# Four-layer trunk of feed-forward, convolution, attention and spatial gating blocks

A Trainium2 kernel in Tile, and a series of changes to it. Each change is traced through the code, then its result is given.

Two streams, one per 128 rows of x, are Python generators that `advance` steps in turn, with stream 0 a few steps ahead; `later` queues work for a later turn. `Weights` loads raw weight units over the sync queue, and each unit is split into an `F32R` high part `hi` and a remainder `lo`, so that a matrix product is three matmuls into a PSUM bank. In feed-forward blocks after the first, the chunks in `SEVENS` run in a side lane, which forms the 2 x 2 block product of both streams with seven products and sums its raw weight blocks in place in four rotating one-slot buffers. Hidden activations are turned through DRAM by `Turned`: a write, a later read, then a split for the down product. Dependencies follow the traced order of accesses to each tile, and a tile waits for a slot of its tag until every access to the slot's earlier holder is done.

## The inputs

The reference program's inputs, by name, type and shape:

~~~text
x: float32 [1, 256, 1024]
positions: int32 [1, 256]
norm_g: float32 [4, 3, 1024]
ffn_gate: float32 [4, 2, 1024, 2816]
ffn_up: float32 [4, 2, 1024, 2816]
ffn_down: float32 [4, 2, 2816, 1024]
conv_w_in: float32 [2, 1024, 3072]
conv_k: float32 [2, 3, 1024]
conv_w_out: float32 [2, 1024, 1024]
mla_w_a: float32 [1, 1024, 416]
mla_q_norm: float32 [1, 256]
mla_w_uq: float32 [1, 256, 1536]
mla_kv_norm: float32 [1, 128]
mla_w_ukv: float32 [1, 128, 2048]
mla_q_gain: float32 [1, 96]
mla_k_gain: float32 [1, 96]
mla_w_o: float32 [1, 1024, 1024]
sg_w_in: float32 [1, 1024, 2048]
sg_v_norm: float32 [1, 1024]
sg_w_s: float32 [1, 8, 128, 128]
sg_b: float32 [1, 8, 128]
sg_w_out: float32 [1, 1024, 1024]
~~~

## The kernel

This version passes the check below. Parts that the changes do not touch are left out, as marked.

~~~python
import math
from collections import deque
from contextlib import ExitStack
from fractions import Fraction
import numpy as np
import concourse.bass as bass
import concourse.tile as tile
from concourse import bass_utils, mybir
from concourse._compat import with_exitstack
from concourse.masks import make_identity
F32 = mybir.dt.float32
F32R = mybir.dt.float32r
BF16 = mybir.dt.bfloat16
I32 = mybir.dt.int32
AF = mybir.ActivationFunctionType
ALU = mybir.AluOpType
AX = mybir.AxisListType
PSUM = bass.MemoryType.PSUM
DRAM = bass.MemoryType.DRAM
ET = mybir.EngineType
P = 128
D = 1024
SEQ = 256
NT = SEQ // P
NK = D // P
DFF = 2816
EPS = 1e-6
DEPTH = 4
HEADS = 16
QL, KVL = 256, 128
NOPE, ROPE, VH = 64, 32, 64
QH = NOPE + ROPE
GROUPS = 8
MASKED = -(2.0 ** 100)
UNIT = 1024
N_UNITS = 9
N_RAW = 6
N_SLOTS = 29
N_BIG = 4
N_DRAM = 5
AHEAD = 4
CHAIN_AHEAD = 3
LAG = 4
CLOSE_AT, CLOSE_LAG = 10, 1
H_READ, H_TAKE, SEVENS_READ = 7, 2, 4
SEVENS, RATE = (3, 4), 1.25
SEVENS_TAIL = 10
DOWN_TAIL, OUT_TAIL = 12, 4
X_TURN, X_WRITE, X_READ, X_TAKE = 2, 1, 3, 12
IDLE_FIRST, IDLE_DMA, IDLE_PE, IDLE_MLA = 1, 2, 2, 4
K_POOL, K_SUM, K_SCALE, K_TURN, Q_ROPE, Q_TURN, Q_SUM, Q_WAIT = 2, 2, 3, 2, 1, 3, 3, 3
Q_POOL, R_POOL = 2, 0
S_TURN, PV, O_TURN, O_WAIT = (5, 4), 2, 2, (3, 3)
T0_PACE = 2
C_TURN, C_WAIT = 2, 0
U_WAIT = (4, 0)
WARM = (4, 3)
MANUAL = {ET.PE, ET.Activation, ET.DVE, ET.Pool, ET.SP}
FF_CHUNKS = [(c, min(512, DFF - c)) for c in range(0, DFF, 512)]
class Blank:
    def __getattr__(self, _):
        return self
    def __call__(self, *_, **__):
        return self
    def __getitem__(self, _):
        return self
class Weights:
    def __init__(self, nc, raw_pool, pool, matrices, order):
        self.nc, self.raw_pool, self.pool, self.matrices = nc, raw_pool, pool, matrices
        self.rehearsed = order is None
        self.order = order or []
        self.index = {key: n for n, key in enumerate(self.order)}
        self.made = []
        self.half_made = []
        self.loaded = []
        self.held = 0
        self.wanted = 0
    def load(self, upto):
        while len(self.loaded) < min(upto, len(self.order)):
            m, k, n, c0, width, _ = self.order[len(self.loaded)]
            view = self.matrices[m[0]][m[1:]].rearrange("(kt p) n -> p kt n", p=P)[:, k : k + n, c0 : c0 + width]
            raw = self.raw_pool.tile([P, n, width], F32, tag="raw", name=f"raw{len(self.loaded)}")
            self.nc.sync.dma_start(out=raw, in_=view)
            self.loaded.append(raw)
    def make(self):
        u = len(self.made)
        if u == len(self.order):
            return
        _, _, n, _, width, _ = self.order[u]
        self.load(u + 1)
        hi = self.pool.tile([P, n, width], F32R, tag="whi", name=f"whi{u}")
        lo = self.pool.tile([P, n, width], F32R, tag="wlo", name=f"wlo{u}")
        for part in self.parts(u, n):
            self.nc.scalar.activation(hi[:, part], self.loaded[u][:, part], AF.Copy)
        self.made.append((hi, lo, n))
        self.half_made.append((hi, lo, self.loaded[u], u + 1 + N_RAW, self.parts(u, n)))
    def parts(self, u, n):
        return [slice(k, k + 1) for k in range(n)] if u < 2 else [slice(0, n)]
    def complete(self):
        for hi, lo, src, upto, parts in self.half_made:
            for part in parts:
                self.nc.vector.tensor_tensor(out=lo[:, part], in0=src[:, part], in1=hi[:, part].bitcast(F32), op=ALU.subtract)
            self.wanted = max(self.wanted, upto)
        self.half_made.clear()
        self.hold(0)
    def hold(self, by):
        self.held += by
        if not self.held:
            self.load(self.wanted)
    def get(self, key, ahead):
        if self.rehearsed:
            if key not in self.index:
                self.index[key] = len(self.order)
                self.order.append(key)
            return Blank(), Blank(), key[2]
        u = self.index[key]
        for _ in range(2):
            if len(self.made) < min(len(self.order), u + ahead):
                self.make()
        return self.made[u]
@with_exitstack
def trunk(ctx: ExitStack, tc: tile.TileContext, x, positions, norm_g, ffn_gate, ffn_up, ffn_down,
          conv_w_in, conv_k, conv_w_out, mla_w_a, mla_q_norm, mla_w_uq, mla_kv_norm, mla_w_ukv,
          mla_q_gain, mla_k_gain, mla_w_o, sg_w_in, sg_v_norm, sg_w_s, sg_b, sg_w_out, out):
    const = ctx.enter_context(tc.tile_pool(name="const", bufs=1))
    raw_pool = ctx.enter_context(tc.tile_pool(name="raw", bufs=N_RAW))
    sevens_pool = ctx.enter_context(tc.tile_pool(name="sevens", bufs=1))
    w_pool = ctx.enter_context(tc.tile_pool(name="w", bufs=N_UNITS))
    slots = ctx.enter_context(tc.tile_pool(name="slots", bufs=N_SLOTS))
    bigs = ctx.enter_context(tc.tile_pool(name="bigs", bufs=N_BIG))
    small = ctx.enter_context(tc.tile_pool(name="small", bufs=8))
    dram = ctx.enter_context(tc.tile_pool(name="dram", bufs=N_DRAM, space=DRAM))
    banks = ctx.enter_context(tc.tile_pool(name="banks", bufs=8, space=PSUM))
# ... lines 134 to 139 left out
def program(nc, pools, order, x, positions, norm_g, ffn_gate, ffn_up, ffn_down,
# ... lines 141 to 144 left out
    def name(tag):
        ids[0] += 1
        return f"{tag}_{ids[0]}"
    def slot(shape, dtype=F32):
        return slots.tile(shape, dtype, tag="s", name=name("s"))
    def big(shape):
        return bigs.tile(shape, F32, tag="big", name=name("big"))
    def acc():
        return banks.tile([P, 512], F32, tag="bank", name=name("acc"))
    def trp():
        return banks.tile([P, 4, P], F32, tag="bank", name=name("tr"))
    def tiny(n, tag, bufs=4):
        return small.tile([P, n], F32, tag=tag, name=name(tag), bufs=bufs)
    def fixed(shape, tag, dtype=F32):
        return const.tile(shape, dtype, tag=tag, name=tag)
    turn = [0]
    put_off = []
    def later(turns, fn):
        ids[0] += 1
        put_off.append((turn[0] + turns, ids[0], fn))
    def run_due():
        due = sorted(p for p in put_off if p[0] <= turn[0])
        for p in due:
            put_off.remove(p)
        for p in due:
            p[2]()
    matrices = {
        "gate": ffn_gate, "up": ffn_up, "down": ffn_down, "conv_in": conv_w_in, "conv_out": conv_w_out, "w_a": mla_w_a,
        "w_ukv": mla_w_ukv, "w_uq": mla_w_uq, "w_o": mla_w_o, "sg_in": sg_w_in, "sg_out": sg_w_out}
    W = Weights(nc, raw_pool, w_pool, matrices, order)
    in_chain = [False] * NT
    pause = [0] * NT
    lag = [LAG]
    lanes = []
    credit = [0.0]
    own = [0] * NT
    def unit(t, m, k, n, c0, width, ahead=AHEAD):
        copy = 0
        if own[t]:
            own[t] -= 1
            copy = 1
        return W.get((m, k, n, c0, width, copy), min(ahead, AHEAD if not any(in_chain) else CHAIN_AHEAD))
    xs = [fixed([P, D], f"x{t}") for t in range(NT)]
    ident = fixed([P, P], "ident")
    ident_r = fixed([P, P], "ident_r", F32R)
    neg_half = fixed([P, 4], "neg_half")
    half = fixed([P, 1], "half")
    causal_r = fixed([P, P], "causal_r", F32R)
    n_rows = [DEPTH * 3 * NK, 2 * 3 * NK + GROUPS + QL // P + KVL // P + 2]
    C_CONV, C_SGB, C_QN, C_KVN, C_QG, C_KG = 0, 48, 56, 58, 59, 60
    columns = [fixed([P, n], f"columns{i}") for i, n in enumerate(n_rows)]
    rows = [slot([P, P]) for _ in range(2)]
    def make_columns(n):
        tr = trp()
        nc.tensor.transpose(tr[:, 0, : n_rows[n]], rows[n][: n_rows[n]], ident[: n_rows[n], : n_rows[n]])
        nc.vector.tensor_copy(out=columns[n], in_=tr[:, 0, : n_rows[n]])
    def column(at, n=1):
        return columns[1][:, at : at + n]
    def start():
        nc.sync.dma_start(out=xs[0][:, : D // 2], in_=x[0, :P, : D // 2])
        nc.scalar.dma_start(out=rows[0][: n_rows[0]], in_=norm_g.rearrange("i j (k p) -> (i j k) p", p=P))
        nc.sync.dma_start(out=xs[0][:, D // 2 :], in_=x[0, :P, D // 2 :])
        W.load(2)
        for t in range(1, NT):
            nc.sync.dma_start(out=xs[t], in_=x[0, t * P : (t + 1) * P, :])
        if order is not None:
            make_identity(nc, ident)
        nc.gpsimd.memset(neg_half, -0.5)
        nc.gpsimd.memset(half, 0.5)
        nc.vector.tensor_copy(out=ident_r, in_=ident)
        warm = acc()
        scrap = tiny(1, "scrap", 1)
        def warm_up(n):
            for _ in range(n):
                nc.tensor.matmul(warm, lhsT=ident_r, rhs=ident_r.unsqueeze(1).broadcast_to([P, 4, P]), start=True, stop=True)
        warm_up(WARM[0])
        later(3, lambda: warm_up(WARM[1]))
        later(4, lambda: nc.vector.tensor_copy(out=scrap, in_=warm[:, :1]))
        make_columns(0)
        for n in range(2, 5):
            later(n, W.make)
        nc.gpsimd.memset(rows[1], 0.0)
        at = 0
        for src in (conv_k.rearrange("a w (k p) -> (a w k) p", p=P), sg_b[0], mla_q_norm.rearrange("o (k p) -> (o k) p", p=P),
                    mla_kv_norm, mla_q_gain, mla_k_gain):
            nc.gpsimd.dma_start(out=rows[1][at : at + src.shape[0], : src.shape[1]], in_=src)
            at += src.shape[0]
        later(40, lambda: make_columns(1))
        causal = slot([P, P])
        nc.gpsimd.memset(causal, 0.0)
        nc.gpsimd.affine_select(out=causal, in_=causal, compare_op=ALU.is_ge, fill=MASKED, base=0,
                                pattern=[[-1, P]], channel_multiplier=1)
        later(41, lambda: nc.vector.tensor_copy(out=causal_r, in_=causal))
    def split(src, shape):
        hi, lo = slot(shape, F32R), slot(shape, F32R)
        nc.scalar.activation(hi, src, AF.Copy)
        nc.vector.tensor_tensor(out=lo, in0=src, in1=hi.bitcast(F32), op=ALU.subtract)
        return hi, lo
    def transposed(parts):
        tr = trp()
        for n, part in enumerate(parts):
            nc.tensor.transpose(tr[: part.shape[-1], n, :], part, ident)
        return tr
    def lhs_of(src, n):
        tr = transposed([src[:, k * P : (k + 1) * P] for k in range(n)])
        return split(tr[:, :n, :], [P, n, P])
    class Turned:
        def __init__(self, z, n):
            self.n = n
            self.d = dram.tile([4, 32, 4, n, 32], F32, tag="turn", name=name("turn"))
            later(1, lambda: nc.sync.dma_start(out=self.d.rearrange("i a j k b -> (i a) j k b"), in_=z))
        def read(self):
            self.y = (big if self.n > 4 else slot)([P, 4, self.n, 32])
            for j in range(4):
                nc.sync.dma_start(out=self.y[32 * j : 32 * j + 32], in_=self.d[:, :, j].rearrange("i a k b -> a i k b"))
        def take(self, k):
            m = min(4, self.n - k)
            hi, lo = slot([P, m, P], F32R), slot([P, m, P], F32R)
            src = self.y[:, :, k : k + m].rearrange("p i k b -> p k i b")
            nc.scalar.activation(hi.rearrange("p k (i b) -> p k i b", b=32), src, AF.Copy)
            nc.vector.tensor_tensor(out=lo.rearrange("p k (i b) -> p k i b", b=32), in0=src,
                                    in1=hi.bitcast(F32).rearrange("p k (i b) -> p k i b", b=32), op=ALU.subtract)
            return hi, lo
    def products(banks, a, k, w, wk, cols, first, last):
        ah, al, wh, wl = a[0], a[1], w[0], w[1]
        for ps, c in zip(banks, cols):
            nc.tensor.matmul(ps, lhsT=ah[:, k, :], rhs=wh[:, wk, c], start=first, stop=False)
            nc.tensor.matmul(ps, lhsT=ah[:, k, :], rhs=wl[:, wk, c], start=False, stop=False)
        for ps, c in zip(banks, cols):
            nc.tensor.matmul(ps, lhsT=al[:, k, :], rhs=wh[:, wk, c], start=False, stop=last)
    def linear(t, a, m, c0, width, n_kt, ps=None, k0=0, k1=None):
        ps = ps or acc()
        k = k0
# ... lines 278 to 284 left out
        return ps
    def linear_group(t, a, parts, width, n_kt):
        ps = [acc() for _ in parts]
        for k0 in range(0, n_kt, n_kt // 2):
# ... lines 289 to 293 left out
    def rows_into_x(t, a, m, ks, tail, factor, then):
# ... lines 295 to 314 left out
        in_chain[t] = True
    def power(src, bias, scale, width, tag):
        m = tiny(width, "ms")
        nc.gpsimd.tensor_scalar(m, src, scale, bias, op0=ALU.mult, op1=ALU.add)
        r = tiny(width, tag)
        nc.gpsimd.tensor_tensor(out=r, in0=m, in1=neg_half[:, :width], op=ALU.pow)
        return r
# ... lines 322 to 324 left out
    def square_sum(src):
        ss = tiny(1, "ss", 8)
        junk = slot([P, src.shape[-1]], BF16)
        nc.scalar.activation(junk, src, AF.Square, accum_out=ss)
        return ss
    def square_x(t, h):
        sums_of_x[t][h] = square_sum(x_half(t, h))
# ... lines 332 to 339 left out
    def x_half(t, h):
        return xs[t][:, h * 512 : (h + 1) * 512]
    def residual(t, ps, h, factor):
        part = x_half(t, h)
        if factor == 1.0:
            nc.vector.tensor_tensor(out=part, in0=ps, in1=part, op=ALU.add)
        else:
            nc.vector.scalar_tensor_tensor(out=part, in0=ps, scalar=factor, in1=part, op0=ALU.mult, op1=ALU.add)
    def gain_at(i, which, h):
        g0 = (i * 3 + which) * NK + 4 * h
        return columns[0][:, g0 : g0 + 4]
    def prepare_x(t, h, turns, i, which, halves_by_dma, evened):
# ... lines 352 to 354 left out
        def take(y):
            xg = slot([P, 4, P])
            for k in range(4):
                nc.scalar.activation(xg[:, k, :].rearrange("p (i b) -> p i b", b=32), y[:, :, k], AF.Copy, scale=g[:, k : k + 1])
            lhs[t][h] = split(xg, [P, 4, P]) + (xg,)
        later(1, lambda: square_x(t, h))
# ... lines 361 to 363 left out
        if halves_by_dma[h]:
            turn_half(src, take, turns)
        else:
            later(X_TURN, lambda: turn_by_pe(t, h, g, src))
    def turn_half(src, take, turns):
        z = slot([P, 4, 4, 32])
        nc.vector.transpose(z.rearrange("p j k b -> p k j b"), src.rearrange("p (k j b) -> p k j b", j=4, b=32))
        d = dram.tile([4, 32, 4, 4, 32], F32, tag="xturn", name=name("xturn"))
        y = slot([P, 4, 4, 32])
        def write():
            W.hold(1)
            nc.sync.dma_start(out=d.rearrange("i a j k b -> (i a) j k b"), in_=z)
        def read():
            for j in range(4):
                nc.sync.dma_start(out=y[32 * j : 32 * j + 32], in_=d[:, :, j].rearrange("i a k b -> a i k b"))
            W.hold(-1)
        later(X_WRITE, write)
        later(X_READ, read)
        later(turns, lambda: take(y))
    def turn_by_pe(t, h, g, src):
        tr = transposed([src[:, k * P : (k + 1) * P] for k in range(4)])
        xg = slot([P, 4, P])
        nc.vector.tensor_tensor(out=xg, in0=tr, op=ALU.mult, in1=g.unsqueeze(2).broadcast_to([P, 4, P]))
        lhs[t][h] = split(xg, [P, 4, P]) + (xg,)
    class Lhs:
        def __init__(self, t):
            self.t = t
        def __getitem__(self, h):
            assert lhs[self.t][h] is not None, (self.t, h)
            return lhs[self.t][h]
    def normed(t, idle, evened=False):
        for _ in range(idle):
            yield
        in_chain[t] = False
        r, rms = factor(sums_of_x[t])
        last, scales[t] = scales[t], (r, rms)
        if evened:
            r = tiny(1, "evened", 8)
            nc.gpsimd.tensor_tensor(out=r, in0=scales[t][0], in1=last[1], op=ALU.mult)
        return Lhs(t), r
    def ffn(t, i, j, shared, then):
        with_sevens = i + j > 0
        seven = SEVENS if with_sevens else ()
        a, r = yield from normed(t, IDLE_FIRST if i + j == 0 else (IDLE_DMA, IDLE_PE)[j], with_sevens)
        shared["r", t] = r
        if t == NT - 1 and seven:
            lanes.append(sevens(i, j, seven, shared, blocks_of[i, j]))
        gate, up, down = (("gate", i, j), ("up", i, j), ("down", i, j))
        plain = [n for n in range(len(FF_CHUNKS)) if n not in seven]
        ks = [k for n in plain + list(seven) for k in range(4 * n, 4 * n + FF_CHUNKS[n][1] // P)]
        tail = SEVENS_TAIL if seven else DOWN_TAIL
        full = len(ks) - tail
        hs = [None] * len(FF_CHUNKS)
        sg = [None] * len(FF_CHUNKS)
        z = []
        def gate_done(n, ps):
            w = FF_CHUNKS[n][1]
            sg[n] = slot([P, w])
            nc.scalar.activation(sg[n], ps[:, :w], AF.Silu, scale=r)
# ... lines 423 to 452 left out
        def read(n):
            rec, k0 = shared["rec", t, n]
            if k0 == 0:
                rec.read()
        def take(n):
            rec, k0 = shared["rec", t, n]
            hs[n] = rec.take(k0)
        events = {}
        first = sum(FF_CHUNKS[n][1] for n in plain) // 64
        for n in range(len(FF_CHUNKS)):
            k = ks.index(4 * n)
            at = first + (k if k < full else full + (k - full) // 2)
            events.setdefault(at - (SEVENS_READ if n in seven else H_READ), []).append(lambda n=n: read(n))
            events.setdefault(at - H_TAKE, []).append(lambda n=n: take(n))
        if seven and t == 0:
            events.setdefault(CLOSE_AT, []).append(lambda: follow(CLOSE_LAG))
        for at, _ in enumerate(body()):
            for event in events.get(at, ()):
                event()
            yield
    def follow(turns):
        t = int(turns > lag[0])
        pause[t] += abs(turns - lag[0])
        lag[0] = turns
    blocks_of = {}
    buffers = {"21": 0, "11": 1, "12": 2, "22": 3}
    def next_buffers():
        buffers.update({"11": buffers["21"], "12": buffers["11"], "22": buffers["12"], "21": buffers["22"]})
    def block_of(i, j, n, m, name_):
        row, col = int(name_[0]) - 1, int(name_[1]) - 1
        c0 = FF_CHUNKS[n][0] + 256 * col
        view = matrices[m][i, j].rearrange("(kt p) n -> p kt n", p=P)[:, 4 * row : 4 * row + 4, c0 : c0 + 256]
        raw = sevens_pool.tile([P, 4, 256], F32, tag=f"block{buffers[name_]}", name=name("block"))
        nc.sync.dma_start(out=raw, in_=view)
        return raw
    def load_first(i, j, every):
        raws = blocks_of[i, j] = {}
        for n, block in enumerate(("21", "11", "12", "22")):
            def load(block=block):
                raws[block] = block_of(i, j, SEVENS[0], "gate", block)
            later(1 + every * n, load)
    def sevens(i, j, chunks, shared, first):
        (a11, a12), (a21, a22) = lhs[0], lhs[1]
        units = [(n, m) for n in chunks for m in ("gate", "up")]
        raws = [first] + [{} for _ in units[1:]]
        def load(u, *names):
            for name_ in names:
                if u < len(units):
                    raws[u][name_] = block_of(i, j, *units[u], name_)
        forms = {}
        def combine(x, y, op):
            f = slot([P, 4, P])
            nc.vector.tensor_tensor(out=f, in0=x, in1=y, op=op)
            return f
        def high(key, src, pool, shape):
            hi, lo = (pool.tile(shape, F32R, tag=tag, name=name(tag)) for tag in ("whi", "wlo")) if pool else (slot(shape, F32R), slot(shape, F32R))
            nc.scalar.activation(hi, src, AF.Copy)
            forms[key] = hi, lo, src
        def low(key):
            hi, lo, src = forms[key]
            nc.vector.tensor_tensor(out=lo, in0=src, in1=hi.bitcast(F32), op=ALU.subtract)
        forms_of_x = {}
        def form(key, x, y, op):
            forms_of_x[key] = combine(x, y, op)
            return forms_of_x[key]
        def high_x(key):
            high(key, forms_of_x[key], None, [P, 4, P])
        right = ("11", "11", "11", "21", "12", "11", "22")
        added = (None, "12", "22", None, "22", "21", None)
        last = 7 * len(units) - 1
        def sum_of(s):
            u, q = divmod(s, 7)
            if s <= last and added[q]:
                to = raws[u][right[q]]
                nc.vector.tensor_tensor(out=to, in0=to, in1=raws[u][added[q]], op=ALU.add)
        def high_of(s):
            if s <= last:
                high(s, raws[s // 7][right[s % 7]], w_pool, [P, 4, 256])
        s1 = form("s1", a21[2], a22[2], ALU.subtract)
        yield
        s2 = form("s2", s1, a11[2], ALU.subtract)
        high_x("s1")
        high_of(0)
        yield
        low("s1")
        form("s3", a11[2], a21[2], ALU.subtract)
        high_x("s2")
        yield
        low(0)
        sum_of(1)
        high_x("s3")
        yield
        low("s2")
        form("s4", a12[2], s2, ALU.add)
        high_of(1)
        yield
        pending = []
        y = z = x = None
        gates = [None, None]
        outs = [None, None]
        def snapshot(ps):
            v = slot([P, 256])
            nc.scalar.activation(v, ps[:, :256], AF.Copy)
            return v
        def add(to, ps, v, op):
            nc.vector.tensor_tensor(out=to, in0=ps[:, :256], in1=v, op=op)
        r = [shared["r", t] for t in range(NT)]
        def gate_halves(y, z, u2, vs):
            def first():
                nc.scalar.activation(vs[1][:, :256], y[:, :256], AF.Silu, scale=r[1])
            def second():
                add(vs[0][:, 256:], z, u2, ALU.subtract)
            def third():
                nc.scalar.activation(vs[1][:, 256:], vs[1][:, 256:], AF.Silu, scale=r[1])
                nc.scalar.activation(vs[0], vs[0], AF.Silu, scale=r[0])
                gates[:] = vs
            return [first, second, third]
        def up_halves(y, z, u2, vs, n, sg):
            def times_gate(t, cols, src):
                nc.vector.scalar_tensor_tensor(out=vs[t][:, cols], in0=src, scalar=r[t], in1=sg()[t][:, cols], op0=ALU.mult, op1=ALU.mult)
            def turn_over(t):
                zt = slot([P, 4, 4, 32])
                nc.vector.transpose(zt.rearrange("p j k b -> p k j b"), vs[t].rearrange("p (k j b) -> p k j b", j=4, b=32))
                shared["rec", t, n] = Turned(zt, 4), 0
            def first():
                times_gate(1, slice(0, 256), y[:, :256])
            def second():
                add(vs[0][:, 256:], z, u2, ALU.subtract)
            def third():
                times_gate(1, slice(256, 512), vs[1][:, 256:])
                turn_over(1)
            def fourth():
                times_gate(0, slice(0, 512), vs[0])
                turn_over(0)
            return [first, second, third, fourth]
        for s in range(last + 1):
            u, q = divmod(s, 7)
            if s + 1 <= last:
                low(s + 1)
            sum_of(s + 2)
            if q == 3:
                next_buffers()
                load(u + 1, "11")
            if q == 4:
                load(u + 1, "12", "22")
            if q == 5:
                load(u + 1, "21")
            if pending:
                pending.pop(0)()
            if q == 1:
                v1 = snapshot(y)
            elif q == 3:
                v2 = snapshot(y)
            elif q == 4:
                vs = [slot([P, 512]) for _ in range(NT)]
                add(vs[0][:, :256], x, v1, ALU.add)
            elif q == 5:
                v3 = snapshot(y)
            elif q == 6:
                add(vs[1][:, 256:], z, v3, ALU.subtract)
            yield
            if q == 0:
                y = acc()
            elif q == 1:
                z = acc()
            elif q == 3:
                x = acc()
            ps = (y, z, y, x, y, y, z)[q]
            left = (a11, forms["s1"], forms.get("s2"), a12, forms.get("s3"), a22, forms.get("s4"))
            ah, al, wh, wl = left[q][0], left[q][1], forms[s][0], forms[s][1]
            for k in range(4):
                for n, (f, w) in enumerate(((ah, wh), (ah, wl), (al, wh))):
                    nc.tensor.matmul(ps[:, :256], lhsT=f[:, k, :], rhs=w[:, k, :], start=q in (0, 1, 3) and k + n == 0, stop=k == 3 and n == 2,
                                     skip_group_check=True)
            del forms[s]
            high_of(s + 2)
            if s == 0:
                low("s3")
                high_x("s4")
            if s == 1:
                low("s4")
            if q == 6:
                if u % 2 == 0:
                    pending += gate_halves(y, z, v2, vs)
                else:
                    pending += up_halves(y, z, v2, vs, chunks[u // 2], lambda: gates)
            yield
        while pending:
            pending.pop(0)()
            yield
        follow(LAG)
    def conv(t, i, ia, shared, then):
        a, r = yield from normed(t, IDLE_DMA)
        ms = [None] * 2
        def convolved(j, z):
            zp = transposed([z[:, k * P : (k + 1) * P] for k in range(4)])
            zT = slot([P, 4, P + 2])
            if t == 0:
                nc.vector.memset(zT[:, :, 0:2], 0.0)
            else:
                nc.vector.tensor_copy(out=zT[:, :, 0:2], in_=shared["z", t - 1, j][:, :, P : P + 2])
            nc.scalar.activation(zT[:, :, 2 : P + 2], zp, AF.Copy)
            shared["z", t, j] = zT
            cv = slot([P, 4, P])
# ... lines 657 to 663 left out
        def gated(j, bs):
            bT = transposed([bs[:, k * P : (k + 1) * P] for k in range(4)])
            m = slot([P, 4, P])
            nc.vector.tensor_tensor(out=m, in0=bT, in1=shared["cv", t, j], op=ALU.mult)
            ms[j] = split(m, [P, 4, P])
        cs = [None] * 2
        def c_done(j, ps):
            cs[j] = slot([P, 512])
            nc.scalar.activation(cs[j], ps, AF.Copy, scale=r)
        def h_done(j, ps):
            z = slot([P, 512])
            nc.vector.scalar_tensor_tensor(out=z, in0=ps, scalar=r, in1=cs[j], op0=ALU.mult, op1=ALU.mult)
            later(4, lambda: convolved(j, z))
        def b_done(j, ps):
            bs = slot([P, 512])
            nc.scalar.activation(bs, ps, AF.Copy, scale=r)
            later(3, lambda: gated(j, bs))
# ... lines 681 to 691 left out
    def prepare_spatial(ic):
        def load():
            for j in range(2):
                g = slot([P, 512])
                nc.gpsimd.dma_start(out=g, in_=sg_v_norm[ic, 512 * j : 512 * j + 512].partition_broadcast(P))
                sg_gain.append(g)
                ws = slot([P, 4, P])
                nc.gpsimd.dma_start(out=ws, in_=sg_w_s[ic, 4 * j : 4 * j + 4].rearrange("g t s -> t g s"))
                later(10 + j, lambda j=j, ws=ws: mask(j, ws))
        def mask(j, ws):
            wm = slot([P, 4, P])
            nc.gpsimd.affine_select(out=wm, in_=ws, compare_op=ALU.is_ge, fill=0.0, base=0,
                                    pattern=[[0, 4], [-1, P]], channel_multiplier=1)
            later(6, lambda: turn_over(j, wm))
        def turn_over(j, wm):
            tr = transposed([wm[:, k, :] for k in range(4)])
            sg_wT[j] = slot([P, 4, P])
            nc.scalar.activation(sg_wT[j], tr, AF.Copy)
# ... lines 710 to 725 left out
        def normal(j):
            vn = slot([P, 512])
            nc.vector.scalar_tensor_tensor(out=vn, in0=vs[j], scalar=rv[0], in1=sg_gain[j], op0=ALU.mult, op1=ALU.mult)
            later(2, lambda: mix(j, vn))
# ... lines 730 to 738 left out
        def gated(j, m):
            ms[j] = lhs_of(m, 4)
        us = [None] * 2
        def u_done(j, ps):
            us[j] = slot([P, 512])
            nc.scalar.activation(us[j], ps, AF.Gelu_apprx_tanh, scale=r)
            later(U_WAIT[j], lambda: u_mixed(j))
        def u_mixed(j):
            m = slot([P, 512])
            nc.vector.tensor_tensor(out=m, in0=us[j], in1=mixed[j].rearrange("p k n -> p (k n)"), op=ALU.mult)
            later(2, lambda: gated(j, m))
# ... lines 750 to 758 left out
    def prepare_rope():
        eng = nc.gpsimd
        H = ROPE // 2
        inv_freq = const.tile([P, H], F32, tag="inv_freq", name="inv_freq")
# ... lines 763 to 765 left out
        pos_i = const.tile([P, NT], I32, tag="pos_i", name="pos_i")
        nc.gpsimd.dma_start(out=pos_i, in_=positions[0].rearrange("(t p) -> p t", p=P), allow_slow_non_contiguous=True)
        pos = const.tile([P, NT], F32, tag="pos", name="pos")
        eng.tensor_copy(out=pos, in_=pos_i)
        n_el = NT * H
        def t_():
            return small.tile([P, n_el], F32, tag="rope", name=name("rope"), bufs=12)
# ... lines 773 to 775 left out
        MAGIC = 1.5 * 2.0 ** 23
        def rounded(src, scale):
            y = t_()
            eng.tensor_scalar(y, src, scale, MAGIC, op0=ALU.mult, op1=ALU.add)
            z = t_()
            eng.tensor_scalar(z, y, MAGIC, None, op0=ALU.subtract)
            return z
        def fma(a, c, b):
            y = t_()
            eng.tensor_scalar(y, a, float(c), None, op0=ALU.mult)
            z = t_()
            eng.tensor_tensor(out=z, in0=y, in1=b, op=ALU.add)
            return z
# ... lines 789 to 794 left out
        PI_F = Fraction("3.14159265358979323846264338327950288419716939937510582097494459")
# ... lines 796 to 819 left out
        LIM = 3.1415925
# ... lines 821 to 830 left out
    def prepare_mla(ib):
        H = ROPE // 2
        got = {}
        def angles():
            nc.gpsimd.tensor_tensor(out=qk_gain, in0=column(C_QG + ib), in1=column(C_KG + ib), op=ALU.mult)
            nc.gpsimd.memset(qk_gain[NOPE:QH], 1.0)
            for n, src in (("q", mla_q_gain), ("k", mla_k_gain)):
                got[n] = fixed([P, ROPE], n + "_pe")
                nc.gpsimd.dma_start(out=got[n], in_=src[ib, NOPE:].partition_broadcast(P))
            got["angles"] = prepare_rope()
        def circular():
            for n, src in zip(("sin", "cos"), got["angles"]):
                got[n] = fixed([P, NT, H], n)
                nc.scalar.activation(got[n].rearrange("p t h -> p (t h)"), src, AF.Sin)
# ... lines 845 to 856 left out
    def rope_into(dst, src, table, t, n):
        H = ROPE // 2
        cc, ss = table
        u, v = (small.tile([P, n, ROPE], F32, tag=f"ro{n}", name=name("ro"), bufs=4) for _ in range(2))
# ... lines 861 to 865 left out
    def mla(t, i, ib, shared, then):
# ... lines 867 to 907 left out
        def reduced(ss, sq):
            if sq is not None:
                nc.vector.tensor_reduce(out=ss, in_=sq, axis=AX.X, op=ALU.add)
            return ss
        def keys(b, w):
            ps = acc()
            products([ps], c, 0, w, 0, [slice(512 * (b % 2), 512 * (b % 2) + 512)], True, True)
            kv = slot([P, 4, NOPE + VH])
            nc.scalar.activation(kv, ps.rearrange("p (h d) -> p h d", d=NOPE + VH), AF.Copy, scale=rkv)
            kv_parts.append(kv)
            sq = head_squares(kv, NOPE, K_POOL)
            later(K_SUM, lambda: keys_sum(kv, sq))
        def keys_sum(kv, sq):
            ss = reduced(*sq)
            m = tiny(4, "msk")
            nc.gpsimd.tensor_scalar(m, ss, 1.0 / QH, base, op0=ALU.mult, op1=ALU.add)
            rk = tiny(4, "rk")
            nc.gpsimd.tensor_tensor(out=rk, in0=m, in1=neg_half, op=ALU.pow)
            later(K_SCALE, lambda: keys_scaled(kv, rk))
# ... lines 927 to 933 left out
        def keys_turned(kn):
            tr = transposed([kn[:, k, :] for k in range(4)])
            y = slot([QH, 4, P])
            nc.scalar.activation(y, tr[:QH], AF.Copy)
            kT.append(y)
        def queries(b, w):
            ps = acc()
            for k in range(2):
                products([ps[:, :384]], c, 1 + k, w, k, [slice(0, 384)], k == 0, k == 1)
            q = slot([P, 4, QH])
            nc.scalar.activation(q, ps[:, :384].rearrange("p (h d) -> p h d", d=QH), AF.Copy, scale=rq)
            sq = head_squares(q, QH, Q_POOL)
            later(Q_ROPE, lambda: rope_into(q[:, :, NOPE:], q[:, :, NOPE:], tables["q"], t, 4))
            later(Q_SUM, lambda: queries_sum(b, sq))
            later(Q_TURN, lambda: queries_turned(q))
        def queries_sum(b, sq):
            ss = reduced(*sq)
            m = tiny(4, "msk")
            nc.gpsimd.tensor_scalar(m, ss, QH * EPS, None, op0=ALU.add)
            nc.gpsimd.tensor_tensor(out=fs[:, 4 * b : 4 * b + 4], in0=m, in1=neg_half, op=ALU.pow)
        def queries_turned(q):
            tr = transposed([q[:, k, :] for k in range(4)])
            y = slot([QH, 4, P])
            nc.scalar.activation(y, tr[:QH], AF.Copy, scale=qk_gain[:QH])
            qT.append(y)
        for b in range(4):
            if b % 2 == 0:
                w = unit(t, ("w_ukv", ib), 0, 1, 512 * b, 1024)
            keys(b, w)
            yield
        for b in range(4):
            queries(b, unit(t, ("w_uq", ib), 0, 2, 384 * b, 384, 4 - b))
            yield
        for _ in range(Q_WAIT):
            yield
        n_kb = t + 1
        per = 4 // n_kb
        os_ = [None] * 2
        sums = tiny(HEADS, "psum")
        banks = {}
        def scores(h0):
            sc = acc()
            scv = sc.rearrange("p (h k n) -> p h k n", h=per, k=n_kb)
            nc.tensor.matmul(scv[:, :, n_kb - 1, :], lhsT=ident_r, rhs=causal_r.unsqueeze(1).broadcast_to([P, per, P]),
                             start=True, stop=True, skip_group_check=True)
            for i in range(per):
                h = h0 + i
                for kb in range(n_kb):
                    nc.tensor.matmul(scv[:, i, kb, :], lhsT=qT[h // 4][:, h % 4, :], rhs=shared["kT", kb][h // 4][:, h % 4, :],
                                     start=False, stop=True, skip_group_check=True)
            mx = tiny(per, "mx")
            nc.vector.tensor_reduce(out=mx, in_=sc.rearrange("p (h n) -> p h n", h=per), axis=AX.X, op=ALU.max)
            nb = tiny(per, "nb")
            nc.vector.scalar_tensor_tensor(out=nb, in0=mx, scalar=-1.0, in1=fs[:, h0 : h0 + per], op0=ALU.mult, op1=ALU.mult)
            p = slot([P, per, n_kb, P])
            for i in range(per):
                nc.scalar.activation(p[:, i], scv[:, i], AF.Exp, bias=nb[:, i : i + 1], scale=fs[:, h0 + i : h0 + i + 1],
                                     accum_out=sums[:, h0 + i : h0 + i + 1])
            return p
        def values(h0, p):
            b8 = h0 // 8
            if h0 % 8 == 0:
                banks[b8] = acc()
            ops = banks[b8]
            tr = transposed([p[:, i, kb, :] for i in range(per) for kb in range(n_kb)])
            pT = slot([P, 4, P])
            nc.vector.tensor_copy(out=pT, in_=tr)
            later(PV, lambda: times_v(h0, pT, ops))
        def times_v(h0, pT, ops):
            b8 = h0 // 8
            for i in range(per):
                h = h0 + i
                for kb in range(n_kb):
                    nc.tensor.matmul(ops[:, (h % 8) * VH : (h % 8 + 1) * VH], lhsT=pT[:, i * n_kb + kb, :],
                                     rhs=shared["v", kb][h // 4][:, h % 4, NOPE:], start=(kb == 0), stop=(kb == n_kb - 1))
            if h0 % 8 + per == 8:
                rs = tiny(8, "rs")
                nc.vector.reciprocal(out=rs, in_=sums[:, 8 * b8 : 8 * b8 + 8])
                o = slot([P, 8, VH])
                nc.vector.tensor_tensor(out=o, in0=ops.rearrange("p (h d) -> p h d", d=VH),
                                        in1=rs.unsqueeze(2).broadcast_to([P, 8, VH]), op=ALU.mult)
                later(O_TURN, lambda: finish(b8, o))
        def finish(b8, o):
            os_[b8] = lhs_of(o.rearrange("p h d -> p (h d)"), 4)
        if t == 0:
            load_first(i, 1, 4)
        for h0 in range(0, HEADS, per):
            p = scores(h0)
            later(S_TURN[t], lambda h0=h0, p=p: values(h0, p))
            if t == 0 and h0 >= 4:
                W.make()
            for _ in range(1 if t else T0_PACE):
                yield
        for _ in range(O_WAIT[t]):
            yield
        yield from rows_into_x(t, lambda k: os_[k // 4], ("w_o", ib), range(NK), OUT_TAIL, 1.0, then)
    kinds = {"ffn": (ffn, None), "conv": (conv, None), "mla": (mla, prepare_mla), "spatial": (spatial, prepare_spatial)}
    blocks = []
    counts = [0, 0, 0]
    for i in range(DEPTH):
# ... lines 1034 to 1037 left out
    def stream(t):
        for h in range(2):
            yield
            turn_by_pe(t, h, gain_at(0, 0, h), x_half(t, h))
            later(1, lambda h=h: square_x(t, h))
        for n, (kind, i, j) in enumerate(blocks):
            if t == 0 and n + 1 < len(blocks):
                prepare = kinds[blocks[n + 1][0]][1]
                if prepare:
                    prepare(blocks[n + 1][2])
            then = None
            if n + 1 < len(blocks):
                next_kind, next_i, next_j = blocks[n + 1]
                if next_kind == "ffn":
                    then = (next_i, 2 * next_j, (n % 3 == 2, True), True)
                else:
                    then = (next_i, 1, (True, next_kind != "mla"), False)
            yield from kinds[kind][0](t, i, j, shareds[n], then)
    start()
    streams = [stream(t) for t in range(NT)]
    live = [True] * NT
    def advance(t):
        W.complete()
        live[t] = next(streams[t], "end") != "end"
        turn[0] += 1
        run_due()
        if lanes:
            beside()
    def beside():
        if not all(half_ is not None for tile_ in lhs for half_ in tile_):
            return
        credit[0] += RATE
        while lanes and credit[0] >= 1:
            credit[0] -= 1
            if next(lanes[0], "end") == "end":
                lanes.pop()
                credit[0] = 0.0
    for _ in range(LAG):
        advance(0)
    while any(live):
        for t in reversed(range(NT)):
            if pause[t]:
                pause[t] -= 1
            elif live[t]:
                advance(t)
    while put_off:
        turn[0] += 1
        run_due()
    return W.order
_INS = ["x", "positions", "norm_g", "ffn_gate", "ffn_up", "ffn_down", "conv_w_in", "conv_k", "conv_w_out",
        "mla_w_a", "mla_q_norm", "mla_w_uq", "mla_kv_norm", "mla_w_ukv", "mla_q_gain", "mla_k_gain", "mla_w_o",
        "sg_w_in", "sg_v_norm", "sg_w_s", "sg_b", "sg_w_out"]
_OUT = (1, SEQ, D)
def kernel(**inputs):
    import concourse.bacc as _bacc
    nc = _bacc.Bacc("TRN2", target_bir_lowering=False, num_devices=1)
    arrays, args = {}, []
    for name in _INS:
        a = np.ascontiguousarray(inputs[name])
        arrays[f"in_{name}_dram"] = a
        args.append(nc.dram_tensor(f"in_{name}_dram", a.shape, mybir.dt.from_np(a.dtype), kind="ExternalInput").ap())
    args.append(nc.dram_tensor("out_dram", _OUT, F32, kind="ExternalOutput").ap())
# ... lines 1100 to 1104 left out
~~~

## The check

Each version is built for the chip and then run in the instruction-level simulator with its race detector on. The run must end, and the outputs must be finite and agree with the reference within bounds. A version can fail by a data race (a PSUM bank conflict among them), a semaphore race, a deadlock, NaN or inf, wrong values, a read of memory that it has not written, or a refusal by the build. The simulator fills memory that was never written with NaN and refuses most reads of bytes that still belong to an earlier tile. Tile gives a tile its slot at its first write; tiles of one tag take their slots in the order in which the code first writes them, while other ready work may be reordered; a deadlock over slots is found when the kernel is built.

## Change 1, to the kernel above

This one passes the check and is taken as given; some later changes start from it.

~~~diff
--- before.py
+++ after.py
@@ -42,8 +42,8 @@
 CHAIN_AHEAD = 3
 LAG = 4
 CLOSE_AT, CLOSE_LAG = 10, 1
-H_READ, H_TAKE, SEVENS_READ = 7, 2, 4
-SEVENS, RATE = (3, 4), 1.25
+H_READ, H_TAKE, SEVENS_READ = 7, 2, 5
+SEVENS, RATE, SETUP_RATE = (3, 4), 1.5, 0.8
 SEVENS_TAIL = 10
 DOWN_TAIL, OUT_TAIL = 12, 4
 X_TURN, X_WRITE, X_READ, X_TAKE = 2, 1, 3, 12
@@ -54,7 +54,7 @@
 T0_PACE = 2
 C_TURN, C_WAIT = 2, 0
 U_WAIT = (4, 0)
-WARM = (4, 3)
+WARM = (4, 6)
 MANUAL = {ET.PE, ET.Activation, ET.DVE, ET.Pool, ET.SP}
 FF_CHUNKS = [(c, min(512, DFF - c)) for c in range(0, DFF, 512)]
 class Blank:
@@ -176,14 +176,14 @@
     pause = [0] * NT
     lag = [LAG]
     lanes = []
-    credit = [0.0]
+    credit, started = [0.0], [False]
     own = [0] * NT
-    def unit(t, m, k, n, c0, width, ahead=AHEAD):
+    def unit(t, m, k, n, c0, width):
         copy = 0
         if own[t]:
             own[t] -= 1
             copy = 1
-        return W.get((m, k, n, c0, width, copy), min(ahead, AHEAD if not any(in_chain) else CHAIN_AHEAD))
+        return W.get((m, k, n, c0, width, copy), AHEAD if not any(in_chain) else CHAIN_AHEAD)
     xs = [fixed([P, D], f"x{t}") for t in range(NT)]
     ident = fixed([P, P], "ident")
     ident_r = fixed([P, P], "ident_r", F32R)
@@ -478,12 +478,15 @@
     buffers = {"21": 0, "11": 1, "12": 2, "22": 3}
     def next_buffers():
         buffers.update({"11": buffers["21"], "12": buffers["11"], "22": buffers["12"], "21": buffers["22"]})
-    def block_of(i, j, n, m, name_):
+    def block_of(i, j, n, m, name_, onto=None):
         row, col = int(name_[0]) - 1, int(name_[1]) - 1
         c0 = FF_CHUNKS[n][0] + 256 * col
         view = matrices[m][i, j].rearrange("(kt p) n -> p kt n", p=P)[:, 4 * row : 4 * row + 4, c0 : c0 + 256]
+        if onto is not None:
+            nc.gpsimd.dma_start(out=onto, in_=view, accum_op=ALU.add)
+            return onto
         raw = sevens_pool.tile([P, 4, 256], F32, tag=f"block{buffers[name_]}", name=name("block"))
-        nc.sync.dma_start(out=raw, in_=view)
+        nc.gpsimd.dma_start(out=raw, in_=view)
         return raw
     def load_first(i, j, every):
         raws = blocks_of[i, j] = {}
@@ -522,30 +525,39 @@
         last = 7 * len(units) - 1
         def sum_of(s):
             u, q = divmod(s, 7)
-            if s <= last and added[q]:
-                to = raws[u][right[q]]
+            if s > last:
+                return
+            to = raws[u][right[q]]
+            if q == 4:
+                block_of(i, j, *units[u], added[q], to)
+            else:
                 nc.vector.tensor_tensor(out=to, in0=to, in1=raws[u][added[q]], op=ALU.add)
         def high_of(s):
             if s <= last:
                 high(s, raws[s // 7][right[s % 7]], w_pool, [P, 4, 256])
         s1 = form("s1", a21[2], a22[2], ALU.subtract)
         yield
+        yield
         s2 = form("s2", s1, a11[2], ALU.subtract)
         high_x("s1")
         high_of(0)
+        yield
         yield
         low("s1")
         form("s3", a11[2], a21[2], ALU.subtract)
         high_x("s2")
         yield
+        yield
         low(0)
         sum_of(1)
+        sum_of(4)
         high_x("s3")
         yield
         low("s2")
         form("s4", a12[2], s2, ALU.add)
         high_of(1)
         yield
+        started[0] = True
         pending = []
         y = z = x = None
         gates = [None, None]
@@ -587,9 +599,22 @@
             return [first, second, third, fourth]
         for s in range(last + 1):
             u, q = divmod(s, 7)
+            if q == 1:
+                v1 = snapshot(y)
+            elif q == 3:
+                v2 = snapshot(y)
+            elif q == 4:
+                vs = [slot([P, 512]) for _ in range(NT)]
+                add(vs[0][:, :256], x, v1, ALU.add)
+                vz = snapshot(z)
+            elif q == 5:
+                nc.vector.tensor_tensor(out=vs[1][:, 256:], in0=vz, in1=y[:, :256], op=ALU.subtract)
             if s + 1 <= last:
                 low(s + 1)
-            sum_of(s + 2)
+            if (s + 2) % 7 in (1, 2):
+                sum_of(s + 2)
+            if (s + 2) % 7 == 1:
+                sum_of(s + 5)
             if q == 3:
                 next_buffers()
                 load(u + 1, "11")
@@ -599,17 +624,6 @@
                 load(u + 1, "21")
             if pending:
                 pending.pop(0)()
-            if q == 1:
-                v1 = snapshot(y)
-            elif q == 3:
-                v2 = snapshot(y)
-            elif q == 4:
-                vs = [slot([P, 512]) for _ in range(NT)]
-                add(vs[0][:, :256], x, v1, ALU.add)
-            elif q == 5:
-                v3 = snapshot(y)
-            elif q == 6:
-                add(vs[1][:, 256:], z, v3, ALU.subtract)
             yield
             if q == 0:
                 y = acc()
@@ -626,6 +640,8 @@
                                      skip_group_check=True)
             del forms[s]
             high_of(s + 2)
+            if (s + 3) % 7 == 5:
+                sum_of(s + 3)
             if s == 0:
                 low("s3")
                 high_x("s4")
@@ -962,7 +978,7 @@
             keys(b, w)
             yield
         for b in range(4):
-            queries(b, unit(t, ("w_uq", ib), 0, 2, 384 * b, 384, 4 - b))
+            queries(b, unit(t, ("w_uq", ib), 0, 2, 384 * b, 384))
             yield
         for _ in range(Q_WAIT):
             yield
@@ -1020,8 +1036,6 @@
         for h0 in range(0, HEADS, per):
             p = scores(h0)
             later(S_TURN[t], lambda h0=h0, p=p: values(h0, p))
-            if t == 0 and h0 >= 4:
-                W.make()
             for _ in range(1 if t else T0_PACE):
                 yield
         for _ in range(O_WAIT[t]):
@@ -1066,12 +1080,12 @@
     def beside():
         if not all(half_ is not None for tile_ in lhs for half_ in tile_):
             return
-        credit[0] += RATE
+        credit[0] += RATE if started[0] else SETUP_RATE
         while lanes and credit[0] >= 1:
             credit[0] -= 1
             if next(lanes[0], "end") == "end":
                 lanes.pop()
-                credit[0] = 0.0
+                credit[0], started[0] = 0.0, False
     for _ in range(LAG):
         advance(0)
     while any(live):
~~~

## Change 2, on top of change 1

~~~diff
--- before.py
+++ after.py
@@ -80,7 +80,8 @@
             m, k, n, c0, width, _ = self.order[len(self.loaded)]
             view = self.matrices[m[0]][m[1:]].rearrange("(kt p) n -> p kt n", p=P)[:, k : k + n, c0 : c0 + width]
             raw = self.raw_pool.tile([P, n, width], F32, tag="raw", name=f"raw{len(self.loaded)}")
-            self.nc.sync.dma_start(out=raw, in_=view)
+            for part in self.parts(len(self.loaded), n):
+                self.nc.sync.dma_start(out=raw[:, part], in_=view[:, part])
             self.loaded.append(raw)
     def make(self):
         u = len(self.made)
@@ -91,7 +92,10 @@
         hi = self.pool.tile([P, n, width], F32R, tag="whi", name=f"whi{u}")
         lo = self.pool.tile([P, n, width], F32R, tag="wlo", name=f"wlo{u}")
         for part in self.parts(u, n):
-            self.nc.scalar.activation(hi[:, part], self.loaded[u][:, part], AF.Copy)
+            if self.order[u][0][0] == "w_uq":
+                self.nc.vector.tensor_copy(out=hi[:, part], in_=self.loaded[u][:, part])
+            else:
+                self.nc.scalar.activation(hi[:, part], self.loaded[u][:, part], AF.Copy)
         self.made.append((hi, lo, n))
         self.half_made.append((hi, lo, self.loaded[u], u + 1 + N_RAW, self.parts(u, n)))
     def parts(self, u, n):
@@ -103,6 +107,11 @@
             self.wanted = max(self.wanted, upto)
         self.half_made.clear()
         self.hold(0)
+    def complete_first_part(self):
+        if self.half_made:
+            hi, lo, src, _, parts = self.half_made[0]
+            part = parts.pop(0)
+            self.nc.vector.tensor_tensor(out=lo[:, part], in0=src[:, part], in1=hi[:, part].bitcast(F32), op=ALU.subtract)
     def hold(self, by):
         self.held += by
         if not self.held:
@@ -203,6 +212,7 @@
     def start():
         nc.sync.dma_start(out=xs[0][:, : D // 2], in_=x[0, :P, : D // 2])
         nc.scalar.dma_start(out=rows[0][: n_rows[0]], in_=norm_g.rearrange("i j (k p) -> (i j k) p", p=P))
+        W.load(1)
         nc.sync.dma_start(out=xs[0][:, D // 2 :], in_=x[0, :P, D // 2 :])
         W.load(2)
         for t in range(1, NT):
@@ -380,10 +390,12 @@
         later(X_WRITE, write)
         later(X_READ, read)
         later(turns, lambda: take(y))
-    def turn_by_pe(t, h, g, src):
+    def turn_by_pe(t, h, g, src, between=None):
         tr = transposed([src[:, k * P : (k + 1) * P] for k in range(4)])
         xg = slot([P, 4, P])
         nc.vector.tensor_tensor(out=xg, in0=tr, op=ALU.mult, in1=g.unsqueeze(2).broadcast_to([P, 4, P]))
+        if between:
+            between()
         lhs[t][h] = split(xg, [P, 4, P]) + (xg,)
     class Lhs:
         def __init__(self, t):
~~~

The change splits the first two units' loads by part, moves one load earlier, makes the `w_uq` high parts on the vector engine, and adds two hooks. Two things are to be checked: whether the vector `tensor_copy` gives a `hi` that the `lo` subtraction completes exactly, and whether a vector write waiting for a `whi` slot never precedes vector work needed to free that slot.

`complete` subtracts the stored `hi[:, part].bitcast(F32)` from the raw part. Whatever rounded value `tensor_copy` leaves in the `F32R` tile, `lo` takes the remainder of that value, so hi + lo returns the weight to the precision of `lo`. The vector engine already writes `F32R` in `lo` and `ident_r`. The loads by part write the same slices that `make` reads.

`whi` has 9 slots, and the lane, which shares the tag, has ended before an attention block, so unit u needs nothing younger than unit u-9 to be done. `advance` begins with `W.complete()` and one `get` makes at most 2 units, so the `lo` of u-9 is traced before the copy for u. `AHEAD` bounds u to g+3 when stream 0 gets unit g, so the holder is g-6 or older. Stream 1 trails by 4 steps, advances first in a round, and the key and query loops take at most one unit per step; its matmuls on g-6 are traced too. The vector work they need stands before the copy. The diff adds no call of `complete_first_part` and passes no `between`.

Verdict: it passes the check.

Result: the version passed the check.

## Change 3, on top of change 1

~~~diff
--- before.py
+++ after.py
@@ -80,7 +80,8 @@
             m, k, n, c0, width, _ = self.order[len(self.loaded)]
             view = self.matrices[m[0]][m[1:]].rearrange("(kt p) n -> p kt n", p=P)[:, k : k + n, c0 : c0 + width]
             raw = self.raw_pool.tile([P, n, width], F32, tag="raw", name=f"raw{len(self.loaded)}")
-            self.nc.sync.dma_start(out=raw, in_=view)
+            for part in self.parts(len(self.loaded), n):
+                self.nc.sync.dma_start(out=raw[:, part], in_=view[:, part])
             self.loaded.append(raw)
     def make(self):
         u = len(self.made)
@@ -528,7 +529,7 @@
             if s > last:
                 return
             to = raws[u][right[q]]
-            if q == 4:
+            if q in (4, 5):
                 block_of(i, j, *units[u], added[q], to)
             else:
                 nc.vector.tensor_tensor(out=to, in0=to, in1=raws[u][added[q]], op=ALU.add)
@@ -615,6 +616,8 @@
                 sum_of(s + 2)
             if (s + 2) % 7 == 1:
                 sum_of(s + 5)
+            if (s + 2) % 7 == 3:
+                sum_of(s + 4)
             if q == 3:
                 next_buffers()
                 load(u + 1, "11")
@@ -640,8 +643,6 @@
                                      skip_group_check=True)
             del forms[s]
             high_of(s + 2)
-            if (s + 3) % 7 == 5:
-                sum_of(s + 3)
             if s == 0:
                 low("s3")
                 high_x("s4")
~~~

The change splits the first two units' loads by part, makes the lane's q = 5 sum an accumulating DMA from DRAM, and issues it earlier. Two things are to be checked: whether `high` and `low` of product 2 have read block "11" before the DMA adds "21" into it, and whether the parts written into `raw` cover all that `make` and `complete` read.

For unit u, `high_of(s + 2)` at the end of s = 7u makes the high part of product 2, and `low(s + 1)` at the top of s = 7u+1 makes its low part. A few lines lower in that same top, `(s + 2) % 7 == 3` holds and `sum_of(s + 4)` issues the DMA that adds "21" into "11". It is traced after both reads of the tile it overwrites, so it waits for them; product 2's matmuls read `wh` and `wl`, not the block. The next reader, `high_of(s + 2)` at the end of s = 7u+3, waits for the DMA. The Trainium skill's DMA page gives accumulation to GpSimd DMAs, where `block_of` issues it.

In `load`, `len(self.loaded)` is the index of the unit being loaded, because the append follows the loop. `parts` returns n single slices for index 0 or 1 and `slice(0, n)` otherwise; either list covers all n of `raw`. `make` and `complete` walk the slices for the same u and n, so they read only written bytes.

Verdict: it passes the check.

Result: the version passed the check.

## Change 4, on top of change 3

~~~diff
--- before.py
+++ after.py
@@ -80,8 +80,7 @@
             m, k, n, c0, width, _ = self.order[len(self.loaded)]
             view = self.matrices[m[0]][m[1:]].rearrange("(kt p) n -> p kt n", p=P)[:, k : k + n, c0 : c0 + width]
             raw = self.raw_pool.tile([P, n, width], F32, tag="raw", name=f"raw{len(self.loaded)}")
-            for part in self.parts(len(self.loaded), n):
-                self.nc.sync.dma_start(out=raw[:, part], in_=view[:, part])
+            self.nc.sync.dma_start(out=raw, in_=view)
             self.loaded.append(raw)
     def make(self):
         u = len(self.made)
@@ -543,15 +542,12 @@
         high_x("s1")
         high_of(0)
         yield
-        yield
         low("s1")
         form("s3", a11[2], a21[2], ALU.subtract)
         high_x("s2")
         yield
-        yield
         low(0)
         sum_of(1)
-        sum_of(4)
         high_x("s3")
         yield
         low("s2")
~~~

The change restores single whole-tile loads in `Weights.load` and takes two yields and the `sum_of(4)` call out of the lane's setup. Two things are to be checked: whether each byte of `raw` that `make` reads is written by the single DMA, and whether block "12" of every unit, the first included, holds its sum with "22" before `high_of` reads it for q = 4.

`load` sends one DMA with `out=raw` from a view of the same extents, P by n by width. `make` reads `self.loaded[u][:, part]`, and each slice lies inside that one write, so every byte it reads is written.

In the lane, an argument with q = 4 now reaches `sum_of` only through `sum_of(s + 5)` under `(s + 2) % 7 == 1`. The loop starts at s = 0, so this acts at s = 6, 13 and 20, for products 11, 18 and 25; at s = 27 the argument exceeds `last`. Product 4, in the gate unit of chunk 3, gets no sum. `high_of(4)`, at the end of s = 2, splits plain "12", and the product is s3·b12 in place of s3·(b12 + b22), with s3 = a11 - a21.

From q = 4 on, `y` lacks (a11 - a21)·b22. Both halves of `vs[1]` come from it: `vz` minus `y`, and the `Silu` of `y`. Stream 1's gate is finite but wrong, and through the down product rows 128 to 255 of the output take wrong values.

Verdict: it gives wrong values.

Result: the version gave wrong values.

~~~text
output 0 (1, 256, 1024): relative error 4.790e-01 (under 2e-2 is asked for); farthest at (0, 254, 577): -9.500040054321289 for 22.890731811523438
~~~
